# A change to a kernel

A Trainium2 kernel in raw Bass. Each change is traced through the code before it is run; then its result is given, and at the end why.

## The inputs

From the reference program:

~~~python
D_MODEL = 1024
BATCH = 1
SEQ = 512
DEPTH = 2
WIDTH_A = D_MODEL // 2
HEAD_DIM_A = 64
N_HEADS_A = WIDTH_A // HEAD_DIM_A
DILATED_BRANCHES = ((128, 1), (512, 4), (2048, 16))
ROPE_THETA = 10000.0
WIDTH_R = D_MODEL // 4
N_HEADS_R = 4
V_DIM_R = WIDTH_R // N_HEADS_R
QK_DIM_R = V_DIM_R // 2
RET_CHUNK = 128
WIDTH_G = D_MODEL // 4
N_HEADS_G = 4
V_DIM_G = WIDTH_G // N_HEADS_G
QK_DIM_G = V_DIM_G // 2
GLA_LOW_RANK = 16
GLA_TAU = 16.0
GLA_CHUNK = 64
MIX_WIDTH = WIDTH_A + WIDTH_R + WIDTH_G
PROJ_SIZES = (WIDTH_A, WIDTH_A, WIDTH_A,
              N_HEADS_R * QK_DIM_R, N_HEADS_R * QK_DIM_R, WIDTH_R, WIDTH_R,
              N_HEADS_G * QK_DIM_G, N_HEADS_G * QK_DIM_G, WIDTH_G, WIDTH_G, GLA_LOW_RANK)
PROJ_WIDTH = sum(PROJ_SIZES)
D_FF = 128 * ((8 * D_MODEL // 3 + 127) // 128)
CONV_WIDTH = 3
DEEPNORM_ALPHA = (2 * DEPTH) ** 0.25
DEEPNORM_BETA = (8 * DEPTH) ** -0.25
LN_EPS = 1e-5
HEAD_NORM_EPS = 1e-6
A_WIDTH = 512
A_CONV = 3
B_WIDTH = 512
def setup_inputs(seed=0):
    out = dict(first_inputs(seed))
    for name, value in second_inputs(seed + 1).items():
        if name != "x":
            out[name + "_2"] = value
    return out
def setup_inputs(seed=0):
    import zlib
    import numpy as np
    out = dict(_drawn_inputs(seed))
    spreads = {}
    factors = {'b_alpha': 5.006,
     'mix_scale': 3.635,
     'conv_b': 4.278,
     'ab_conv_b_bias_2': 5.798,
     'ab_ln_g_2': 2.968,
     'ab_ln_b_2': 7.905,
     'diff_lam_2': 2.88,
     'diff_norm_g_2': 3.28,
     'moe_br_g_2': 37.185,
     'moe_br_e_2': 21.751}
    for name, (base, spread) in spreads.items():
        noise = np.random.default_rng([zlib.crc32(name.encode()), seed]).standard_normal(out[name].shape)
        drawn = base * np.exp(spread * noise) if base else spread * noise
        out[name] = jnp.asarray(drawn.astype(out[name].dtype))
    for name, factor in factors.items():
        out[name] = (out[name] * factor).astype(out[name].dtype)
    return out
~~~

## The kernel

This version passes the check below. Parts that the changes do not touch are left out, as marked.

~~~python
from contextlib import ExitStack
import numpy as np
import concourse.bass as bass
from concourse import mybir
F32 = mybir.dt.float32
I32 = mybir.dt.int32
F32R = mybir.dt.float32r
ALU = mybir.AluOpType
ACT = mybir.ActivationFunctionType
AX_X = mybir.AxisListType.X
P = 128
SEQ = 512
D = 1024
DEPTH = 2
TT = SEQ // P
KD = D // P
BANK = 512
HEADS_A, HD_A = 8, 64
VHEAD = HD_A + 1
# ... lines 20 to 24 left out
LOW_RANK = 16
COL_QA, COL_KA, COL_VA = 0, 512, 1024
COL_QR, COL_VR, COL_QG, COL_VG, COL_AG = 1536, 1792, 2304, 2560, 3072
PROJ = COL_AG + LOW_RANK
D_FF = P * ((8 * D // 3 + P - 1) // P)
FT = D_FF // P
# ... lines 31 to 37 left out
    half = dim // 2
# ... lines 39 to 45 left out
def constant_parts():
    parts = {}
# ... lines 48 to 64 left out
    kk = np.arange(P)[:, None]
# ... lines 66 to 74 left out
class Phase:
# ... lines 76 to 79 left out
    def sem(self, name):
        s = self.nc.alloc_semaphore(f"{self.name}_{name}")
        self.sems.append(s)
# ... lines 83 to 97 left out
    def link(self, ins):
        self.n += 1
        ins.then_inc(self.sem, 1)
        self.eng.wait_ge(self.sem, self.n)
def rounded(a):
    return a.bitcast(F32R)
def split_product(nc, out, st, mv, start, stop):
    nc.tensor.matmul(out, rounded(st[0]), rounded(mv[0]), start=start, stop=False)
    nc.tensor.matmul(out, rounded(st[0]), rounded(mv[1]), start=False, stop=False)
    return nc.tensor.matmul(out, rounded(st[1]), rounded(mv[0]), start=False, stop=stop)
class Weights:
    RING = 2
    SLOT = 2048
    def __init__(self, nc, G, name, loads):
        self.nc, self.G, self.loads = nc, G, loads
        sem = lambda n: nc.alloc_semaphore(f"{name}_{n}")
        self.loaded = [sem(f"w_loaded{r}") for r in range(self.RING)]
        self.high = sem("w_high")
        self.split = sem("w_split")
# ... lines 117 to 119 left out
    def load(self, eng, upto=None):
        while self.issued < min(upto or len(self.loads), len(self.loads)):
            s = self.issued
            if s >= self.RING:
                eng.wait_ge(self.split, s - self.RING + 1)
            raw = self.G["w_raw"][:, s % self.RING, :]
            for col, n, step, src in self.loads[s]:
                at = col % step
                to = raw[:, col - at:col - at + n * step].rearrange("p (k n) -> p k n", k=n)
                eng.dma_start(to[:, :, at:at + src.shape[2]], src).then_inc(self.loaded[s % self.RING], 16)
            self.issued += 1
    def then_prefetch(self, eng, following):
        eng.wait_ge(self.split, len(self.loads))
        following.load(eng, self.RING)
    def split_high(self, act, s, last_user):
        n, r = self.columns(s), s % self.RING
        act.wait_ge(self.loaded[r], self.loads_done(s))
        if s >= self.RING:
            act.wait_ge(*last_user(s - self.RING))
# ... lines 139 to 153 left out
    def split_slot(self, dve, s, last_user=None):
# ... lines 155 to 159 left out
        if s >= self.RING:
            dve.wait_ge(*(last_user(s - self.RING) if last_user else (self.used, s - self.RING + 1)))
# ... lines 162 to 164 left out
    def parts(self, s, col, n):
        return [self.G[w][:, s % self.RING, col:col + n] for w in ("w_high", "w_low")]
def k_slots(w, col, width, step=None, parts=2):
    n = KD // parts
    return [[(0, n, step or width, w(h * n * P, (h + 1) * n * P, col, col + width))] for h in range(parts)]
class Split:
    def __init__(self, nc, ph, G, turned, bank):
        self.nc, self.G, self.turned, self.bank = nc, G, turned, bank
        self.high, self.low = ph.sem("high_done"), ph.sem("low_done")
    def places(self, t, j):
        at = lambda a: a[:, 4 * j:4 * j + 4, t * P:(t + 1) * P]
        return self.bank(t, j)[:, :].rearrange("p (k n) -> p k n", k=4), at(self.G["XH"]), at(self.G["XL"])
    def high_part(self, act, t):
        for j in range(2):
            x, high, _ = self.places(t, j)
            act.wait_ge(self.turned, 2 * t + j + 1)
            self.nc.scalar.copy(rounded(high), x).then_inc(self.high, 1)
    def high_parts(self, act):
        for t in range(TT):
            self.high_part(act, t)
    def low_parts(self, dve, t):
        for j in range(2):
# ... lines 187 to 193 stand in the diff
        transposed = ph.sem("transposed")
        ones_set = ph.sem("ones_set")
        c_rows = ph.sb("c_rows", [KD, P])
        c_silu = ph.sb("c_silu", [KD, P])
# ... lines 198 to 201 left out
        X, ps, ident = G["X"], G["ps"], G["ident"]
        split = Split(nc, ph, G, transposed, lambda t, j: ps[2 * t + j])
        block = ph.block()
        @block.sync
        def _(sp):
# ... lines 207 to 212 stand in the diff
            nc.vector.memset(G["eps_ln"][:, :], LN_EPS).then_inc(ones_set, 1)
            nc.vector.memset(G["eps_norm"][:, :], NORM_EPS).then_inc(ones_set, 1)
            for t in range(TT):
                split.low_parts(dve, t)
            dve.wait_ge(c_turned, 1)
            nc.vector.tensor_copy(G["cond"][:, :], ps[0][:, 0:KD]).then_inc(c_copied, 1)
        @block.tensor
        def _(pe):
# ... lines 221 to 230 left out
            nc.tensor.transpose(ps[0][:, 0:KD], c_silu[:, :], ident[0:KD, 0:KD]).then_inc(c_turned, 1)
        @block.scalar
        def _(act):
            split.high_parts(act)
# ... lines 235 to 251 stand in the diff
    QG_JOB = next(i for i, j in enumerate(jobs) if j[3] == COL_QG)
# ... lines 253 to 259 stand in the diff
            return (S["QR"] if m == 0 else S["KR"])[:, :]
        return (S["QA"] if col == COL_QA else S["KA"])[:, m, :]
    def values(i):
        c, m, _, col = jobs[i]
        if col == COL_VA:
            return S["VA"][:, m, :].rearrange("p (h e) -> p h e", e=VHEAD)[:, :, 0:HD_A]
        return (S["VR"] if col == COL_VR else S["VG"])[:, m, :].rearrange("p (h e) -> p h e", e=64)
    with Phase(nc, f"project{l}") as ph:
# ... lines 268 to 271 left out
        low_rank, wal = S["scale"][0:LOW_RANK, 0:SEQ], S["scale"][0:LOW_RANK, SEQ:SEQ + P]
        bal = ph.sb("b_alpha", [P, 1])
# ... lines 274 to 286 left out
        z_done = ph.sem("z_done")
        act_step = ph.sem("act_step")
# ... lines 289 to 294 left out
        ps, XH, XL = G["ps"], G["XH"], G["XL"]
# ... lines 296 to 298 left out
        def _(sp):
            weights.load(sp, 2)
            sp.dma_start(wal, G["d"]["w_alpha"][bass.ds(l, 1), :, :].rearrange("o r n -> (o r) n")).then_inc(alpha_loaded, 16)
            sp.dma_start(bal[:, :], G["d"]["b_alpha"][bass.ds(l, 1), :].rearrange("o p -> p o")).then_inc(alpha_loaded, 16)
            weights.load(sp, 4)
            sp.dma_start(G["consts"][:, :], G["d"]["consts"][:, :]).then_inc(consts_loaded, 16)
            weights.load(sp)
        @block.tensor
        def _(pe):
            def turn(r):
# ... lines 309 to 350 stand in the diff
            r = 0
            for i, (c, m, kind, col) in enumerate(jobs):
                if col == COL_QG:
                    break
                act.wait_ge(product_done, i + 1)
                u = ps[i % BANKS]
                if kind == ROPE:
# ... lines 358 to 362 left out
                elif col == COL_VA:
                    nc.scalar.copy(values(i), u[:, :].rearrange("p (h e) -> p h e", e=HD_A)).then_inc(evacuated, 1)
                elif col == COL_AG:
                    nc.scalar.copy(low_rank, u[0:LOW_RANK, :]).then_inc(evacuated, 1)
                else:
# ... lines 368 to 381 stand in the diff
                    nc.scalar.activation(rest[:, :], rest[:, :], ACT.Exp).then_inc(gates_ready, 1)
        @block.gpsimd
        def _(pool):
            pool.wait_ge(consts_loaded, 16)
            for r, i in enumerate(ropes):
                cos = G["c"]["cos_r" if jobs[i][3] == COL_QR else "cos_a"]
# ... lines 388 to 392 left out
        def _(dve):
# ... lines 394 to 396 left out
            def rope(r):
                i = ropes[r]
                sin = G["c"]["sin_r" if jobs[i][3] == COL_QR else "sin_a"]
                dve.wait_ge(rotated, r + 1)
                if r >= 2:
                    dve.wait_ge(rope_done, r - 1)
                V.tensor_tensor(sinp(r), ps[6 + r % 2][:, :], sin, ALU.mult).then_inc(sin_done, 1)
                dve.wait_ge(sin_done, r + 1)
                dve.wait_ge(cos_done, r + 1)
                V.tensor_tensor(rope_dest(i), sinp(r), cosp(r), ALU.add).then_inc(rope_done, 1)
            def centre(i):
                v = values(i)
                n = v.shape[1]
                dve.wait_ge(evacuated, i + 1)
                link(V.tensor_reduce(head_sums[:, 0:n, 0], v, AX_X, ALU.add))
                link(V.tensor_scalar(head_mean[:, 0:n, 0], head_sums[:, 0:n, 0], 1.0 / 64, None, ALU.mult))
                V.tensor_tensor(v, v, head_mean[:, 0:n, :].to_broadcast([P, n, 64]), ALU.subtract).then_inc(centred, 1)
            def decays():
                dve.wait_ge(act_step, 1)
                link(V.tensor_scalar(zm[:, :], z[:, :], 0.0, 1.0 / 16.0, ALU.min, ALU.mult))
                dve.wait_ge(ln_done, 1)
                link(V.scalar_tensor_tensor(la[:, :], zl[:, :], -1.0 / 16.0, zm[:, :], ALU.mult, ALU.add))
                V.tensor_tensor_scan(cum[:, :], G["c"]["chunk_keep"], la[:, :], 0.0, ALU.mult, ALU.add).then_inc(cum_done, 1)
# ... lines 420 to 440 stand in the diff
            V.scalar_tensor_tensor(S["QG"][:, :], ps[q % BANKS][:, :], QK_G ** -0.5, grow[:, :], ALU.mult, ALU.mult).then_inc(gated, 1)
            dve.wait_ge(product_done, k + 1)
            V.tensor_tensor(S["KG"][:, :], ps[k % BANKS][:, :], shrink[:, :], ALU.mult).then_inc(gated, 1)
            V.tensor_tensor(S["KGR"][:, :], ps[k % BANKS][:, :], rest[:, :], ALU.mult).then_inc(gated, 1)
def pair_values(V, k, h):
    return V[:, k, h * VHEAD:(h + 1) * VHEAD]
def dilated_phase(nc, l, G, S):
# ... lines 448 to 450 left out
    with Phase(nc, f"dilated{l}") as ph:
# ... lines 452 to 467 left out
        ps, ident = G["ps"], G["ident"]
# ... lines 469 to 501 left out
        def _(pe):
# ... lines 503 to 510 left out
            def turn(i):
                hp, t = units[i]
                for m in range(2):
                    pe.wait_ge(exp_done, 2 * i + m + 1)
                    if i >= 1:
                        pe.wait_ge(copied[m], i)
                    for k in range(t + 1):
                        last = nc.tensor.transpose(turn_bank(m)[:, k * P:(k + 1) * P], PR[:, 2 * (i % 2) + m, k * P:(k + 1) * P], ident)
                    last.then_inc(turned, 1)
# ... lines 520 to 539 left out
        def _(dve):
# ... lines 541 to 556 left out
            def finish(i):
                hp, t = units[i]
                dve.wait_ge(mixed, i + 1)
                both = mix_bank(i)[:, 0:2 * VHEAD].rearrange("p (h e) -> p h e", e=VHEAD)
                inv = inv_sum[:, i, :].rearrange("p (h o) -> p h o", o=1)
                nc.vector.reciprocal(inv, both[:, :, HD_A:VHEAD]).then_inc(inv_done, 1)
                dve.wait_ge(inv_done, i + 1)
                nc.vector.tensor_tensor(S["Y"][:, t, 2 * hp * HD_A:2 * (hp + 1) * HD_A].rearrange("p (h e) -> p h e", e=HD_A),
                                        both[:, :, 0:HD_A], inv.to_broadcast([P, 2, HD_A]), ALU.mult).then_inc(out_done, 1)
# ... lines 566 to 576 left out
        def _(act):
# ... lines 578 to 584 left out
            for i, (hp, t) in enumerate(units):
                n = (t + 1) * P
                for m in range(2):
# ... lines 588 to 591 left out
                    nc.scalar.activation(PR[:, 2 * (i % 2) + m, 0:n], SL[:, 2 * (i % 2) + m, 0:n], ACT.Exp, scale=-1.0,
                                         bias=neg_max[:, u:u + 1]).then_inc(exp_done, 1)
# ... lines 594 to 596 left out
def mix_phase(nc, l, G, S, next_weights):
# ... lines 598 to 600 left out
    with Phase(nc, f"mix{l}") as ph:
# ... lines 602 to 631 left out
        ps, ident, c, Y = G["ps"], G["ident"], G["c"], S["Y"]
# ... lines 633 to 639 left out
        split = Split(nc, ph, G, turned, turn_bank)
# ... lines 641 to 645 left out
        def _(pe):
# ... lines 647 to 677 left out
            def turn_rows(t):
                pe.wait_ge(normed, t + 1)
                for j in range(2):
                    for i in range(4):
                        k = 4 * j + i
                        last = nc.tensor.transpose(turn_bank(t, j)[:, i * P:(i + 1) * P], Y[:, t, k * P:(k + 1) * P], ident)
                    last.then_inc(turned, 1)
# ... lines 685 to 696 left out
            for n in range(CHUNKS_G):
                r = GLA_CHUNK * (n % 2)
                nc.tensor.matmul(kv_g_bank(n), kg_t[r:r + GLA_CHUNK, n // 2, :], S["VG"][r:r + GLA_CHUNK, n // 2, :],
# ... lines 700 to 709 stand in the diff
                if n >= 2:
                    act.wait_ge(summed, n - 1)
                nc.scalar.activation(squares[n % 2], a, ACT.Square).then_inc(squared, 1)
            def deviation(t):
                act.wait_ge(summed, TT + t + 1)
                nc.scalar.activation(std[:, t, :], S["square_sums"][:, t, :], ACT.Sqrt, scale=1.0 / 64, bias=G["eps_norm"][:, :]
# ... lines 716 to 724 left out
            next_weights.split_high(act, 0, None)
            for t in range(TT):
# ... lines 727 to 736 stand in the diff
                pool.wait_ge(squared, t + 1)
                nc.gpsimd.tensor_tensor(Y[:, t, 0:512], Y[:, t, 0:512], S["scale"][:, 0:512], ALU.mult).then_inc(scaled, 1)
        @block.vector
        def _(dve):
            V = nc.vector
            link = Chain(dve, dve_step).link
            def sum_squares(n):
                t, h = n % TT, HEADS_A * (n // TT)
                dve.wait_ge(squared, n + 1)
                V.tensor_reduce(S["square_sums"][:, t, h:h + HEADS_A], by_head(squares[n % 2]), AX_X, ALU.add).then_inc(summed, 1)
# ... lines 747 to 772 left out
            def norm(t):
                dve.wait_ge(std_done, t + 1)
                link(V.reciprocal(rstd[:, t, :], std[:, t, :]))
                dve.wait_ge(scaled, t + 1)
                dve.wait_ge(evacuated, t + 1)
                V.tensor_tensor(by_head(Y[:, t, :]), by_head(Y[:, t, :]),
                                rstd[:, t, :].rearrange("p (h o) -> p h o", o=1).to_broadcast([P, HN, 64]), ALU.mult).then_inc(normed, 1)
# ... lines 780 to 786 left out
            sum_squares(0)
            sum_squares(1)
# ... lines 789 to 793 left out
            sum_squares(2)
# ... lines 795 to 798 left out
            sum_squares(3)
            sum_squares(4)
# ... lines 801 to 818 stand in the diff
def row_weights(nc, name, w, KT, G):
    return Weights(nc, G, name, [[(0, ROW_TILES, D, w(k * P, (k + ROW_TILES) * P))] for k in range(0, KT, ROW_TILES)])
def layer_rows(w_dram, l):
    return lambda r0, r1: w_dram[bass.ds(l, 1), r0:r1, :].rearrange("o (k p) n -> p (o k) n", p=P)
def last_tiles(slots):
    a, b = slots - 2, slots - 1
    return [(a, 0), (a, 1), (b, 0), (a, 2), (b, 1), (a, 3), (b, 2), (b, 3)]
def row_products(nc, pe, ps, weights, acts, product_done):
    slots = len(weights.loads)
    def tile(s, t):
        for c in range(2):
            for k in range(ROW_TILES):
                last = split_product(nc, ps[2 * t + c][:, :], acts(s, k, slice(t * P, (t + 1) * P)),
# ... lines 832 to 844 left out
def output_norm_phase(nc, l, G, weights, g_dram, b_dram, next_weights):
    slots = len(weights.loads)
    with Phase(nc, f"mix_out{l}") as ph:
# ... lines 848 to 864 left out
        ps, X, XL, XH, ident = G["ps"], G["X"], G["XL"], G["XH"], G["ident"]
        split = Split(nc, ph, G, turned, lambda t, j: ps[2 * t + j])
# ... lines 867 to 886 left out
        def _(dve):
            chain = Chain(dve, dve_step)
# ... lines 889 to 896 left out
            def norm(t):
                dve.wait_ge(std_done, t + 1)
                chain.link(nc.vector.reciprocal(rstd[:, t:t + 1], std[:, t:t + 1]))
                nc.vector.tensor_scalar(X[:, t, :], X[:, t, :], mv[:, t, 0:1], rstd[:, t:t + 1], ALU.subtract, ALU.mult
                                        ).then_inc(normed, 1)
                dve.wait_ge(normed, t + 1)
                dve.wait_ge(rows_loaded, 32)
                nc.vector.tensor_tensor(X[:, t, :], X[:, t, :], g_row[:, :], ALU.mult).then_inc(scaled, 1)
# ... lines 905 to 914 left out
        def _(act):
            for t in range(TT):
                act.wait_ge(var_done, t + 1)
                nc.scalar.activation(std[:, t:t + 1], mv[:, t, 1:2], ACT.Sqrt, bias=G["eps_ln"][:, :]).then_inc(std_done, 1)
# ... lines 919 to 925 left out
def ffn_weights(nc, l, G):
    up = lambda c: G["d"]["w_up"][bass.ds(l, 1), :, c:c + P].rearrange("o (k p) n -> p (o k) n", p=P)
    down = layer_rows(G["d"]["w_down"], l)
    loads = [[(0, KD, P, up(j * P)), (KD * P, KD, P, up(D_FF + j * P))] for j in range(FT)]
# ... lines 930 to 936 left out
def ffn_phase(nc, l, G, weights, g_dram, b_dram, next_weights):
# ... lines 938 to 943 left out
    jobs = [(j, v) for j in range(FT) for v in range(2)]
    BANKS = 6
    with Phase(nc, f"ffn{l}") as ph:
# ... lines 947 to 994 left out
        ps, X, XH, XL, ident = G["ps"], G["X"], G["XH"], G["XL"], G["ident"]
        split = Split(nc, ph, G, turned, lambda t, j: ps[2 * t + j])
# ... lines 997 to 1043 left out
        def _(pe):
# ... lines 1045 to 1048 left out
            def sum_mod(g):
                pe.wait_ge(mod_added, KD * (g + 1))
# ... lines 1051 to 1059 left out
            for i, (j, v) in enumerate(jobs):
# ... lines 1061 to 1063 left out
                if i >= BANKS:
                    pe.wait_ge(conv_done, i - BANKS + 1)
# ... lines 1066 to 1069 left out
            def tile(s, t):
                toks = slice(t * P, (t + 1) * P)
# ... lines 1072 to 1101 left out
        def _(act):
# ... lines 1103 to 1119 left out
            for t in range(TT):
                act.wait_ge(var_done, t + 1)
                nc.scalar.activation(std[:, t:t + 1], mv[:, t, 1:2], ACT.Sqrt, bias=G["eps_ln"][:, :]).then_inc(std_done, 1)
            split.high_parts(act)
        @block.vector
        def _(dve):
            chain = Chain(dve, dve_step)
# ... lines 1127 to 1139 left out
            def norm(t):
                dve.wait_ge(std_done, t + 1)
                chain.link(nc.vector.reciprocal(rstd[:, t:t + 1], std[:, t:t + 1]))
                nc.vector.tensor_scalar(X[:, t, :], X[:, t, :], mv[:, t, 0:1], rstd[:, t:t + 1], ALU.subtract, ALU.mult
                                        ).then_inc(normed, 1)
                dve.wait_ge(normed, t + 1)
                dve.wait_ge(rows_loaded, 32)
                nc.vector.tensor_tensor(X[:, t, :], X[:, t, :], g_row, ALU.mult).then_inc(scaled, 1)
# ... lines 1148 to 1213 left out
    found, at = {}, 0
# ... lines 1215 to 1218 left out
def parts_room(nc, ctx, G, name):
    sb = lambda n, shape: ctx.enter_context(nc.sbuf_tensor(f"{name}_{n}", shape, F32))
    for n in ("XH", "XL"):
# ... lines 1222 to 1230 stand in the diff
            G["consts"] = sb("consts", list(d["consts"].shape))
            G["c"] = views(G["consts"], parts)
            S = {"Y": sb("mixed", [P, TT, D]), "square_sums": sb("square_sums", [P, TT, D // 64]), "scale": sb("mix_scale", [P, D]),
                 "gates": sb("gates", [P, TT, 512])}
            for n in ("VR", "VG"):
                S[n] = sb(n, [P, TT, 256])
            for n in ("QR", "KR", "QRD", "KRD", "QG", "KG", "KGR", "QGE", "QGO", "grow"):
                S[n] = sb(n, [P, SEQ])
            with ExitStack() as wide:
                for n, width in (("QA", SEQ), ("KA", SEQ), ("VA", HEADS_A * VHEAD)):
                    S[n] = wide.enter_context(nc.sbuf_tensor(f"{n}{l}", [P, 4, width], F32))
                project_phase(nc, l, G, S, project_next)
                dilated_phase(nc, l, G, S)
            mix_weights = row_weights(nc, f"mix_out{l}", layer_rows(d["w_out"], l), KD, G)
            mix_phase(nc, l, G, S, mix_weights)
        ffn = ffn_weights(nc, l, G)
        output_norm_phase(nc, l, G, mix_weights, d["ln1_g"], d["ln1_b"], ffn)
        project_next = project_weights(nc, l + 1, G) if l + 1 < DEPTH else None
        ffn_phase(nc, l, G, ffn, d["ln2_g"], d["ln2_b"], project_next)
# ... lines 1250 to 1255 left out
BUCKETS, MAX_DIST = 32, 128
# ... lines 1257 to 1278 left out
def table_steps():
    own = np.eye(BUCKETS)
# ... lines 1281 to 1285 left out
    parts = {}
# ... lines 1287 to 1300 left out
def norm_mod_phase(nc, name, G, g_dram, shift, scale, following=None, room=None, layer=None):
    with Phase(nc, name) as ph:
        gain = ph.sb("gain", [P, D])
        both = ph.sb("gain_scaled", [P, D])
# ... lines 1305 to 1320 left out
        ps, X = G["ps"], G["X"]
        split = Split(nc, ph, G, turned, lambda t, j: ps[2 * t + j])
# ... lines 1323 to 1334 left out
        def _(act):
# ... lines 1336 to 1340 left out
            nc.scalar.activation(std[:, :], ss[:, :], ACT.Sqrt, scale=1.0 / D, bias=G["eps_norm"][:, :]).then_inc(std_done, 1)
            split.high_parts(act)
        @block.vector
        def _(dve):
# ... lines 1345 to 1347 left out
            nc.vector.scalar_tensor_tensor(both[:, :], scale, 1.0, gain[:, :], ALU.add, ALU.mult).then_inc(gain_done, 1)
# ... lines 1349 to 1379 left out
CONV_JOBS = [job for m in range(4) for job in ((GLU, m), (VAL_B, m))]
CONV_JOBS += [job for m in range(4) for job in ((GATE_C, m), (X_A, m))]
CONV_JOBS += [(GATE_B, m) for m in range(4)]
def conv_weights(nc, G):
    w = lambda part, m: G["d"]["ab_w_in_2"][0, :, part * A_W + m * P:part * A_W + (m + 1) * P].rearrange("(k p) n -> p k n", p=P)
    out = lambda r0, r1: G["d"]["ab_w_out_2"][0, r0:r1, :].rearrange("(k p) n -> p k n", p=P)
    loads = [[(0, KD, P, w(*CONV_JOBS[i])), (KD * P, KD, P, w(*CONV_JOBS[i + 1]))] for i in range(0, len(CONV_JOBS), 2)]
    loads += [[(0, ROW_TILES, D, out(k * P, (k + ROW_TILES) * P))] for k in range(0, KD, ROW_TILES)]
    return Weights(nc, G, "conv_mix", loads)
def conv_mix_phase(nc, G, weights, gate, router):
    jobs = CONV_JOBS
    IN_SLOTS = len(jobs) // 2
    BANKS = 6
# ... lines 1393 to 1399 left out
    with Phase(nc, "conv_mix") as ph:
# ... lines 1401 to 1448 left out
        ps, X, XH, XL, ident = G["ps"], G["X"], G["XH"], G["XL"], G["ident"]
# ... lines 1450 to 1454 left out
        norm = NormRoute(nc, ph, G, router, two_rows(ca, 1), two_rows(ca, 1), two_rows(ca, 0),
# ... lines 1456 to 1548 left out
        def _(act):
# ... lines 1550 to 1557 left out
            def make_diag(m):
                if m > 1:
                    act.wait_ge(diag_used, m - 1)
                for n in range(PE_TAPS):
                    col = 4 * (own_taps(m) + n) + m
                    nc.scalar.activation(diag[:, n, :], ident, ACT.Copy, scale=taps_b[:, col:col + 1]).then_inc(diag_done, 1)
# ... lines 1564 to 1704 left out
    def load(self, sp, w, loaded):
        for name, c0, c1 in (("g", 0, GROUPS), ("e", GROUPS, self.COLS)):
            sp.dma_start(w[:, :, c0:c1], self.d[f"moe_wr_{name}_2"][self.i].rearrange("(k p) n -> p k n", p=P)).then_inc(loaded, 16)
            sp.dma_start(self.b[:, c0:c1], row_of(self.d[f"moe_br_{name}_2"][self.i:self.i + 1, :], c1 - c0)).then_inc(loaded, 16)
# ... lines 1709 to 1711 left out
        self.nc, self.G, self.router = nc, G, router
        self.gain, self.both, self.sq, self.rows, self.features = gain, both, squares, rows, features
# ... lines 1714 to 1756 left out
    def turn(self, pe, t):
        pe.wait_ge(self.shifted, t + 1)
        for j in range(2):
            for n in range(4):
                k = 4 * j + n
                last = self.nc.tensor.transpose(self.G["ps"][2 * t + j][:, n * P:(n + 1) * P], self.rows(t)[:, k * P:(k + 1) * P], self.G["ident"])
            last.then_inc(self.turned, 1)
# ... lines 1764 to 1773 left out
            last = self.nc.tensor.matmul(self.G["ps"][LOGIT_BANK][:, t * Router.COLS:(t + 1) * Router.COLS],
                                         self.features(k // 4)[:, k % 4, t * P:(t + 1) * P], self.w[:, k, :],
                                         start=(k == 0), stop=(k == KD - 1))
# ... lines 1777 to 1779 left out
        self.nc, self.G, self.router = nc, G, router
# ... lines 1781 to 1798 left out
        self.half, self.pairs = kept(1), kept(1)
# ... lines 1800 to 1806 left out
        self.fine, self.eq, self.val, self.both, self.base = [passing(TT, EXPERTS) for _ in range(5)]
# ... lines 1808 to 1815 left out
        self.step = ph.sem("router_step")
# ... lines 1817 to 1835 left out
        nc.tensor.matmul(self.RANK[:, 0:E], c2["before"], self.both[:, 0, :], start=True, stop=True, skip_group_check=True)
        nc.tensor.matmul(self.RANK[:, E:(TT + 1) * E], c2["ones"], flat(self.both[:, :, :]), start=True, stop=False, skip_group_check=True)
        nc.tensor.matmul(self.RANK[:, E:TT * E], c2["before"], flat(self.both[:, 1:TT, :]), start=False, stop=False, skip_group_check=True)
# ... lines 1839 to 1857 left out
        nc, G, c2 = self.nc, self.G, self.G["c2"]
        V = nc.vector
        self.chain = Chain(dve, self.step)
        link = self.chain.link
# ... lines 1862 to 1866 left out
        link(V.tensor_tensor(all3(self.L), G["ps"][LOGIT_BANK][:, 0:TT * Router.COLS].rearrange("p (t n) -> p t n", t=TT),
                             rows(self.router.b[:, :], Router.COLS), ALU.add))
# ... lines 1869 to 1936 left out
        V, G, link = self.nc.vector, self.G, self.chain.link
# ... lines 1938 to 1948 left out
        self.last, self.end = last, end
        self.parity = odd % 2
    def at(self, times, plus=0):
# ... lines 1952 to 1962 left out
    at = slice(block, block + 1) if isinstance(block, int) else bass.ds(block, 1)
# ... lines 1964 to 1982 left out
    step(Step(fewest, further, end=True))
UP_SLOTS, DOWN_SLOTS, PART_PLACES = 4, 2, 3
PLACES = UP_SLOTS + DOWN_SLOTS
KU = KD // 2
KDN = D_EXP // P // DOWN_SLOTS
class ExpertWeights:
    def __init__(self, nc, ctx, i, G):
# ... lines 1990 to 1992 left out
        self.own = 2 * PLACES - borrowed
# ... lines 1994 to 1996 left out
        self.loaded = [nc.alloc_semaphore(f"expert{i}_w_loaded{r}") for r in range(2 * PLACES)]
    def place(self, r):
        return self.raw[:, r, :] if r < self.own else self.more[:, r - self.own, :]
    def load(self, sp, r, parity, e):
        name = ("moe_w_gate_2", "moe_w_gate_2", "moe_w_up_2", "moe_w_up_2", "moe_w_down_2", "moe_w_down_2")[r]
        tiles = KU if r < UP_SLOTS else KDN
        k0 = r % 2 * tiles * P
        at = PLACES * parity + r
        sp.dma_start(self.place(at).rearrange("p (k n) -> p k n", k=tiles),
                     self.d[name][self.i, bass.ds(e, 1), k0:k0 + tiles * P, :].rearrange("o (k p) n -> p (o k) n", p=P)
                     ).then_inc(self.loaded[at], 16)
# ... lines 2008 to 2043 left out
        ps, ident, d = G["ps"], G["ident"], G["d"]
        chain = RouterChain(nc, ph, G, router, G["mod"][:, 4 * D:5 * D], y[:, :, :].rearrange("p r n -> p (r n)"), [x[:, :] for x in xg])
# ... lines 2046 to 2136 left out
            def turn_rows(e, half, first):
                n = 0 if first else e.at(2, 2)
                par = 0 if first else (e.parity + 1) % 2
                if half == 0:
                    pe.wait_ge(rows_loaded[par], 16 if first else e.halved(16, 3))
                if not first or half:
                    pe.wait_ge(x_low, n + half)
                for k in range(KU):
                    last = nc.tensor.transpose(ps[X_BANK][:, k * P:(k + 1) * P], xg[par][:, (KU * half + k) * P:(KU * half + k + 1) * P], ident)
                last.then_inc(rows_turned, 1)
# ... lines 2147 to 2294 left out
class Combine:
    def __init__(self, nc, ph, G, gate_row, rows, gate_on_pool, squares=None):
        self.nc, self.G, self.gate_row, self.rows = nc, G, gate_row, rows
# ... lines 2298 to 2319 left out
    def sum(self, dve, t):
        u = self.rows[1][:, t, :]
        dve.wait_ge(self.gathered[1][t], 16)
        dve.wait_ge(self.weighted, t + 1)
        self.nc.vector.scalar_tensor_tensor(u, u, self.G["gate"][:, 1, t:t + 1], self.rows[0][:, t, :], ALU.mult, ALU.add).then_inc(self.summed, 1)
        if t not in self.on_pool:
            dve.wait_ge(self.summed, t + 1)
            self.nc.vector.tensor_tensor(u, u, self.gate_row, ALU.mult).then_inc(self.gated_by_dve, 1)
# ... lines 2328 to 2331 left out
    def add(self, dve, t):
# ... lines 2333 to 2336 left out
        X = self.G["X"][:, t, :]
# ... lines 2338 to 2354 left out
def bias_norm_phase(nc, G, g_dram, shift, scale, following, layer):
# ... lines 2356 to 2358 left out
    PER, OUTS = 4, 3
    BANKS = 4
# ... lines 2361 to 2364 left out
    column = lambda p, half: 2 * PER * (p // PER) + PER * half + p % PER
# ... lines 2366 to 2378 left out
        both = ph.sb("gain_scaled", [P, D])
# ... lines 2380 to 2406 left out
        ps, c2, d, X = G["ps"], G["c2"], G["d"], G["X"]
        STEP_BANK = 3
        turn_bank = lambda t, j: ps[4 + (2 * t + j) % 4]
        split = Split(nc, ph, G, turned, turn_bank)
# ... lines 2411 to 2490 left out
            def turn_rows(t):
                pe.wait_ge(by_dve if t % 2 else by_pool, t // 2 + 1)
                for j in range(2):
                    if t >= 2:
                        pe.wait_ge(split.low, 2 * (t - 2) + j + 1)
                    for n in range(4):
                        k = 4 * j + n
                        last = nc.tensor.transpose(turn_bank(t, j)[:, n * P:(n + 1) * P], rows[:, t, k * P:(k + 1) * P], G["ident"])
                    last.then_inc(turned, 1)
# ... lines 2500 to 2589 left out
    SLOTS = 2
# ... lines 2591 to 2601 left out
        both = gain
# ... lines 2603 to 2616 left out
        split = Split(nc, ph, G, turned, turn_bank)
# ... lines 2618 to 2634 left out
        ps, XH, XL, d = G["ps"], G["XH"], G["XL"], G["d"]
# ... lines 2636 to 2665 left out
            def turn_rows(t):
                if t == 0:
                    pe.wait_ge(by_dve, 1)
                else:
                    pe.wait_ge(by_pool, t)
                for j in range(2):
                    if t >= 2:
                        pe.wait_ge(split.low, 2 * (t - 2) + j + 1)
                    for i in range(4):
                        k = 4 * j + i
                        last = nc.tensor.transpose(turn_bank(t, j)[:, i * P:(i + 1) * P], rows[:, t, k * P:(k + 1) * P], G["ident"])
                    last.then_inc(turned, 1)
# ... lines 2678 to 2846 left out
        bias = ph.sb("bias", [P, 3, 2, SEQ])
# ... lines 2848 to 2866 left out
        ps, ident = G["ps"], G["ident"]
# ... lines 2868 to 2897 left out
            def turn(i):
                for m in range(2):
                    pe.wait_ge(exp_done, 2 * i + m + 1)
                    if i >= 1:
                        pe.wait_ge(copied[m], i)
                    for k in range(TT):
                        last = nc.tensor.transpose(turn_bank(m)[:, k * P:(k + 1) * P], PR[:, i % 2, m, k * P:(k + 1) * P], ident)
                    last.then_inc(turned, 1)
# ... lines 2906 to 2983 left out
def differential_phase(nc, G, S):
# ... lines 2985 to 2987 left out
    with Phase(nc, "differential") as ph:
        bias = ph.sb("bias", [P, 4, SEQ])
# ... lines 2990 to 3028 left out
        ps, ident, d = G["ps"], G["ident"], G["d"]
# ... lines 3030 to 3032 left out
        def _(sp):
            sp.dma_start(lam[:, :, :], d["diff_lam_2"][0:1, :, :].to_broadcast([P, 4, HD_D])).then_inc(lam_loaded, 16)
            sp.dma_start(gain[:, :], row_of(d["diff_norm_g_2"][0:1, :], VW)).then_inc(lam_loaded, 16)
            for u, (h, t) in enumerate(units):
                if u >= 4:
                    sp.wait_ge(max_done, 2 * (u - 3))
                sp.dma_start(bias[:, u % 4, :], G["bias_dram"][(HEADS_C + h) * TT + t, :, :]).then_inc(bias_loaded[u % 4], 16)
# ... lines 3040 to 3064 left out
            def turn(u):
                pe.wait_ge(attn_done, u + 1)
                if u >= 2:
                    pe.wait_ge(turned_copied, u - 1)
                for k in range(TT):
                    last = nc.tensor.transpose(ps[4 + u % 2][:, k * P:(k + 1) * P], attn[:, u % 2, k * P:(k + 1) * P], ident)
                last.then_inc(turned, 1)
# ... lines 3072 to 3132 left out
        def _(act):
# ... lines 3134 to 3163 left out
            nc.scalar.activation(std[:, :], ss[:, :], ACT.Sqrt, scale=1.0 / VW, bias=G["eps_norm"][:, :]).then_inc(std_done, 1)
def attn_out_phase(nc, G, Y, weights, gate, room, router):
    with Phase(nc, "attn_out") as ph:
# ... lines 3167 to 3171 left out
        ps, X, XH, XL = G["ps"], G["X"], G["XH"], G["XL"]
        slots = len(weights.loads)
        split = Split(nc, ph, G, turned, lambda t, j: ps[2 * t + j])
        part, rows, features, gains = room
        norm = NormRoute(nc, ph, G, router, gains[:, 0:D], gains[:, D:2 * D], Y[:, 0, :], lambda t: rows[:, t, :],
# ... lines 3177 to 3186 left out
        def _(pe):
# ... lines 3188 to 3193 left out
            def tile(s, t):
                toks = slice(t * P, (t + 1) * P)
# ... lines 3196 to 3335 left out
def build(nc, d, parts, parts2):
    with ExitStack() as ctx:
        G = {"d": d}
        G["ps"] = [ctx.enter_context(nc.psum_tensor(f"bank{i}", [P, BANK], F32)) for i in range(8)]
# ... lines 3340 to 3343 left out
        G["cond"] = sb("cond", [P, KD])
        G["mod_dram"] = nc.dram_tensor("modulation_rows", [DEPTH, MOD], F32).ap()
        G["eps_ln"] = sb("eps_ln", [P, 1])
        G["eps_norm"] = sb("eps_norm", [P, 1])
# ... lines 3348 to 3355 stand in the diff
        G["slot_token"] = sb("slot_token", [P, BLOCKS], I32)
        G["gate"] = sb("gate", [P, TOP_E, TT])
# ... lines 3358 to 3376 left out
    parts, parts2 = constant_parts(), constant_parts_2()
# ... lines 3378 to 3390 left out
~~~

## The check

Each version is built for the chip and then run in the instruction-level simulator with its race detector on. The run must end, and the outputs must be finite and agree with the reference within bounds. A version can fail by a data race, a semaphore race, a deadlock, NaN or inf, wrong values, a read of memory that it has not written, or a refusal by the build. The simulator fills memory that was never written with NaN and refuses most reads of bytes that still belong to an earlier tile.

## Change 1, to the kernel above

~~~diff
--- before.py
+++ after.py
@@ -187,7 +187,7 @@
             x, high, low = self.places(t, j)
             dve.wait_ge(self.high, 2 * t + j + 1)
             self.nc.vector.tensor_tensor(rounded(low), x, high, ALU.subtract).then_inc(self.low, 1)
-def load_phase(nc, G):
+def load_phase(nc, G, first_weights):
     with Phase(nc, "load") as ph:
         ident_loaded = ph.sem("ident_loaded")
         x_loaded = ph.sem("x_loaded")
@@ -207,6 +207,7 @@
             sp.dma_start(ident, G["d"]["ident"][:, :]).then_inc(ident_loaded, 16)
             sp.dma_start(X[:, :, :], G["d"]["x"][0].rearrange("(t p) n -> p t n", p=P)).then_inc(x_loaded, 16)
             sp.dma_start(c_rows[:, :], G["d"]["c_2"][:, :].rearrange("o (k p) -> (o k) p", p=P)).then_inc(c_loaded, 16)
+            first_weights.load(sp, Weights.RING)
         @block.vector
         def _(dve):
             nc.vector.memset(G["ones_col"][:, :], 1.0).then_inc(ones_set, 1)
@@ -235,17 +236,31 @@
             act.wait_ge(c_loaded, 16)
             nc.scalar.activation(c_silu[:, :], c_rows[:, :], ACT.Silu).then_inc(c_silu_done, 1)
 FM, TM, ROPE = "feature-major", "token-major", "feature-major, rotated"
-PROJ_CHUNKS = [(COL_VA, 512, TM), (COL_AG, LOW_RANK, FM), (COL_QA, 512, ROPE), (COL_KA, 512, ROPE), (COL_QR, 256, ROPE),
-               (COL_VR, 512, TM), (COL_VG, 512, TM), (COL_QG, 256, FM)]
+PROJ_CHUNKS = [[(COL_VA, 512, TM)], [(COL_QA, 512, ROPE)], [(COL_QR, 256, ROPE), (COL_AG, LOW_RANK, FM)], [(COL_KA, 512, ROPE)],
+               [(COL_VR, 512, TM)], [(COL_VG, 512, TM)], [(COL_QG, 256, FM)]]
+PROJ_STEPS = [sum(max(width, P) for _, width, _ in chunk) for chunk in PROJ_CHUNKS]
 def project_weights(nc, l, G):
     w = lambda r0, r1, c0, c1: G["d"]["w_in"][bass.ds(l, 1), r0:r1, c0:c1].rearrange("o (k p) n -> p (o k) n", p=P)
-    return Weights(nc, G, f"project{l}", [s for col, width, _ in PROJ_CHUNKS
-                                        for s in k_slots(w, col, width, step=max(width, P))])
+    slots = []
+    for chunk, step in zip(PROJ_CHUNKS, PROJ_STEPS):
+        both = [k_slots(w, col, width, step=step) for col, width, _ in chunk]
+        for half in range(2):
+            at, loads = 0, []
+            for (col, width, _), own in zip(chunk, both):
+                (_, n, _, src), = own[half]
+                loads.append((at, n, step, src))
+                at += max(width, P)
+            slots.append(loads)
+    return Weights(nc, G, f"project{l}", slots)
 def project_phase(nc, l, G, S, weights):
-    jobs = []
-    for c, (col, width, kind) in enumerate(PROJ_CHUNKS):
-        for m in range(TT if kind == TM else -(-width // P)):
-            jobs.append((c, m, kind, col))
+    jobs, column = [], []
+    for c, chunk in enumerate(PROJ_CHUNKS):
+        at = 0
+        for col, width, kind in chunk:
+            for m in range(TT if kind == TM else -(-width // P)):
+                jobs.append((c, m, kind, col))
+                column.append(at + (0 if kind == TM else m * P))
+            at += max(width, P)
     of_chunk = [[i for i, j in enumerate(jobs) if j[0] == c] for c in range(len(PROJ_CHUNKS))]
     ropes = [i for i, j in enumerate(jobs) if j[2] == ROPE]
     AG_JOB = next(i for i, j in enumerate(jobs) if j[3] == COL_AG)
@@ -253,7 +268,23 @@
     BANKS = 6
     SLOTS = 2
     KS = KD // SLOTS
-    Z_AT = AG_JOB + 2
+    Z_BANK, Z_FREED = (AG_JOB - 1) % BANKS, AG_JOB - 1 + BANKS
+    Z_SLOT = SLOTS * jobs[AG_JOB][0] + SLOTS
+    VALUES_AT = {}
+    for i, job in enumerate(jobs):
+        if job[2] == TM:
+            first = SLOTS * job[0] + SLOTS + 1
+            VALUES_AT.setdefault(min(first + job[1] // 2, SLOTS * len(PROJ_CHUNKS) - 1), []).append(i)
+    turns, ropes_at = {}, {}
+    for r, i in enumerate(ropes):
+        c = jobs[i][0] + 1
+        while True:
+            spots = [(SLOTS * c + half, j) for half in range(SLOTS) for j in of_chunk[c] if (SLOTS * c + half, j) not in turns]
+            if spots:
+                break
+            c += 1
+        turns[spots[0]] = r
+        ropes_at.setdefault(min(spots[0][0] + 2, SLOTS * len(PROJ_CHUNKS) - 1), []).append(r)
     def rope_dest(i):
         c, m, _, col = jobs[i]
         if col == COL_QR:
@@ -309,42 +340,40 @@
                 i = ropes[r]
                 if r == 0:
                     pe.wait_ge(consts_loaded, 16)
-                if r == 1:
-                    pe.wait_ge(act_step, 1)
                 pe.wait_ge(evacuated, i + 1)
                 if r >= 2:
                     pe.wait_ge(sin_done, r - 1)
                 perm = G["c"]["perm_r" if jobs[i][3] == COL_QR else "perm_a"]
                 nc.tensor.matmul(ps[6 + r % 2][:, :], perm, raw(r), start=True, stop=True).then_inc(rotated, 1)
-            r = 0
-            for c, (col, width, kind) in enumerate(PROJ_CHUNKS):
+            for c, step in enumerate(PROJ_STEPS):
                 for half in range(SLOTS):
                     s = SLOTS * c + half
                     pe.wait_ge(weights.split, s + 1)
                     for i in of_chunk[c]:
-                        m = jobs[i][1]
+                        m, kind = jobs[i][1:3]
                         if half == 0 and i >= BANKS:
                             pe.wait_ge(evacuated, i - BANKS + 1)
+                            if i == Z_FREED:
+                                pe.wait_ge(act_step, 1)
                         for kk in range(KS):
                             k = half * KS + kk
                             if kind == TM:
                                 toks = slice(m * P, (m + 1) * P)
-                                last = split_product(nc, ps[i % BANKS][:, 0:width], (XH[:, k, toks], XL[:, k, toks]),
-                                                     weights.parts(s, kk * width, width), k == 0, k == KD - 1)
+                                last = split_product(nc, ps[i % BANKS][:, 0:step], (XH[:, k, toks], XL[:, k, toks]),
+                                                     weights.parts(s, kk * step, step), k == 0, k == KD - 1)
                             else:
-                                last = split_product(nc, ps[i % BANKS][:, :], weights.parts(s, kk * max(width, P) + m * P, P),
+                                last = split_product(nc, ps[i % BANKS][:, :], weights.parts(s, kk * step + column[i], P),
                                                      (XH[:, k, :], XL[:, k, :]), k == 0, k == KD - 1)
                         if half == SLOTS - 1:
                             last.then_inc(product_done, 1)
                         elif i == of_chunk[c][-1]:
                             last.then_inc(weights.used, 1)
-                        if half == 0 and i == Z_AT:
+                        if s == Z_SLOT and i == of_chunk[c][1]:
                             pe.wait_ge(alpha_loaded, 32)
                             pe.wait_ge(evacuated, AG_JOB + 1)
-                            nc.tensor.matmul(ps[7][:, :], wal, low_rank, start=True, stop=True).then_inc(z_done, 1)
-                        if r < len(ropes) and ropes[r] < of_chunk[c][0]:
-                            turn(r)
-                            r += 1
+                            nc.tensor.matmul(ps[Z_BANK][:, :], wal, low_rank, start=True, stop=True).then_inc(z_done, 1)
+                        if (s, i) in turns:
+                            turn(turns[s, i])
         @block.scalar
         def _(act):
             chain = Chain(act, act_step)
@@ -368,14 +397,14 @@
                     n = 0 if col == COL_VR else 256
                     nc.scalar.copy(values(i), u[:, 0:256].rearrange("p (h e) -> p h e", e=64))
                     nc.scalar.activation(S["gates"][:, m, n:n + 256], u[:, 256:512], ACT.Silu).then_inc(evacuated, 1)
-                if i == of_chunk[2][1]:
+                if i == AG_JOB:
                     act.wait_ge(z_done, 1)
                     act.wait_ge(alpha_loaded, 32)
-                    chain.link(nc.scalar.activation(z[:, :], ps[7][:, :], ACT.Identity, bias=bal[:, :]))
+                    chain.link(nc.scalar.activation(z[:, :], ps[Z_BANK][:, :], ACT.Identity, bias=bal[:, :]))
                     chain.link(nc.scalar.activation(za[:, :], z[:, :], ACT.Abs))
                     chain.link(nc.scalar.activation(ze[:, :], za[:, :], ACT.Exp, scale=-1.0))
                     nc.scalar.activation(zl[:, :], ze[:, :], ACT.Ln, bias=G["ones_col"][:, :]).then_inc(ln_done, 1)
-                if i == of_chunk[4][1]:
+                if i == of_chunk[3][-1]:
                     act.wait_ge(rest_done, 1)
                     nc.scalar.activation(grow[:, :], cum[:, :], ACT.Exp).then_inc(gates_ready, 1)
                     nc.scalar.activation(shrink[:, :], cum[:, :], ACT.Exp, scale=-1.0).then_inc(gates_ready, 1)
@@ -420,21 +449,16 @@
                 dve.wait_ge(cum_done, 1)
                 last = by_chunk(cum)[:, :, GLA_CHUNK - 1:GLA_CHUNK].to_broadcast([P, N_CHUNKS, GLA_CHUNK])
                 V.tensor_tensor(by_chunk(rest), last, by_chunk(cum), ALU.subtract).then_inc(rest_done, 1)
-            r = 0
             for s in range(len(weights.loads)):
                 weights.split_slot(dve, s, last_user)
                 if s == 4:
                     dve.wait_ge(consts_loaded, 16)
-                if s % SLOTS == 1 and s >= SLOTS + 1:
-                    c = s // SLOTS - 1
-                    if PROJ_CHUNKS[c][2] == TM:
-                        for i in of_chunk[c]:
-                            centre(i)
-                if s == 7:
+                for r in ropes_at.get(s, ()):
+                    rope(r)
+                if s == Z_SLOT + 2:
                     decays()
-                while r < len(ropes) and SLOTS * jobs[ropes[r]][0] + SLOTS + 1 <= s:
-                    rope(r)
-                    r += 1
+                for i in VALUES_AT.get(s, ()):
+                    centre(i)
             q, k = QG_JOB, QG_JOB + 1
             dve.wait_ge(gates_ready, 3)
             dve.wait_ge(product_done, q + 1)
@@ -700,10 +724,8 @@
                                  start=True, stop=True).then_inc(kv_g_done, 1)
             for t in range(TT):
                 out(t)
-                if t >= 2:
-                    turn_rows(t - 2)
-            turn_rows(2)
-            turn_rows(3)
+            for t in range(TT):
+                turn_rows(t)
         @block.scalar
         def _(act):
             def square(n, a):
@@ -727,10 +749,8 @@
                 act.wait_ge(mixed, t + 1)
                 square(TT + t, ps[t][:, :])
                 deviation(t)
-                if t >= 2:
-                    split.high_part(act, t - 2)
-            split.high_part(act, 2)
-            split.high_part(act, 3)
+            for t in range(TT):
+                split.high_part(act, t)
         @block.gpsimd
         def _(pool):
             for t in range(TT):
@@ -801,18 +821,18 @@
             evacuate(1)
             gated(5)
             gated(6)
+            sum_squares(5)
             norm(0)
-            sum_squares(5)
             evacuate(2)
+            sum_squares(6)
             norm(1)
-            sum_squares(6)
             evacuate(3)
+            sum_squares(7)
+            norm(2)
             split.low_parts(dve, 0)
-            norm(2)
-            sum_squares(7)
+            norm(3)
+            split.low_parts(dve, 1)
             next_weights.split_low_dve(dve, 0)
-            split.low_parts(dve, 1)
-            norm(3)
             split.low_parts(dve, 2)
             split.low_parts(dve, 3)
 ROW_TILES = Weights.SLOT // D
@@ -1222,9 +1242,8 @@
         G[n] = sb(n, [P, KD, SEQ])
     for n in ("w_raw", "w_high", "w_low"):
         G[n] = sb(n, [P, Weights.RING, Weights.SLOT])
-def first_block(nc, G, parts):
+def first_block(nc, G, parts, project_next):
     d = G["d"]
-    project_next = project_weights(nc, 0, G)
     for l in range(DEPTH):
         with ExitStack() as ctx:
             sb = lambda name, shape: ctx.enter_context(nc.sbuf_tensor(f"{name}{l}", shape, F32))
@@ -3348,8 +3367,9 @@
         G["y_dram"] = nc.dram_tensor("y_rows", [BLOCKS * P, D], F32).ap()
         with ExitStack() as first:
             parts_room(nc, first, G, "first")
-            load_phase(nc, G)
-            first_block(nc, G, parts)
+            project_first = project_weights(nc, 0, G)
+            load_phase(nc, G, project_first)
+            first_block(nc, G, parts, project_first)
         G["consts2"] = sb("consts2", list(d["consts2"].shape))
         G["c2"] = views(G["consts2"], parts2)
         G["mod"] = sb("modulation", [P, 6 * D])
~~~

### Trace

1. Hunks in order.
 - load_phase takes `first_weights` and issues slots 0 and 1 of `w_raw` on sync.
 - PROJ_CHUNKS is regrouped (AG joins QR). `project_weights` interleaves loads, and `jobs` gains `column`.
 - New tables are Z_BANK, Z_FREED, Z_SLOT, VALUES_AT, turns and ropes_at.
 - On the PE, `turn` loses its `act_step` wait. Products use `step`, z goes to Z_BANK, and turns follow the table.
 - On ACT, z moves to after AG_JOB and gates to after `of_chunk[3][-1]`.
 - DVE's ropes, decays and centres follow the tables.
 - The mix phase moves turn_rows, high_part, norm, sum_squares and low_parts.
 - `first_block` and `build` pass the first Weights object.

2. Prefetch. `load` has no wait for s < 2. `parts_room` allocates `w_raw` before `project_weights` and `load_phase`. Later `weights.load(sp, 2)` finds `issued` = 2 and issues nothing, and the splitter waits `loaded[r]`. The semaphores belong to the Weights object and not to the Phase. The lifetime is that of the other prefetches, and the wait on `loaded[r]` orders the reads.

3. Shapes. The chunks are VA, QA, QR+AG, KA, VR, VG, QG, with steps 512, 512, 384, 512, 512, 512, 256. Jobs are c0: 0-3, c1: 4-7, c2: 8, 9 (QR), 10 (AG), c3: 11-14, c4: 15-18, c5: 19-22, c6: 23, 24. That makes 14 slots. For c2 the loads are (0, 4, 384, 256 wide) and (256, 4, 384, 16 wide). `at = col % step` gives 0 and 256, and both land in columns 0 to 1536. AG's stationary slice is kk*384+256 to +384, of which 112 columns are not loaded in this slot. Slots 4 and 5 reuse raw rings 0 and 1, filled over all 2048 columns by slots 2 and 3, so those columns are finite, and only `u[0:LOW_RANK, :]` is read. `columns(s)` is left out.

4. Z bank. AG_JOB = 10, Z_BANK = 9 % 6 = 3, Z_FREED = 15, Z_SLOT = 6. The z matmul follows job 12 in slot 6, after `evacuated >= 11`, so job 9 (bank 3) has been read. Jobs 11-14 use banks 5, 0, 1, 2. Job 15 takes bank 3 after `evacuated >= 10` and `act_step >= 1`, the completion of ACT's read. This replaces the removed r == 1 wait, since bank 7 no longer holds z.

5. Tables. Ropes are r0-3 = jobs 4-7, r4-5 = jobs 8, 9, r6-9 = jobs 11-14.
 - Turns: r0 (4,8), r1 (4,9), r2 (4,10), r3 (5,8), r4 (6,11), r5 (6,12), r6 (8,15), r7 (8,16), r8 (8,17), r9 (8,18).
 - ropes_at, with s+2: slot 6 has r0, r1, r2; slot 7 has r3; slot 8 has r4, r5; slot 10 has r6 to r9.
 - VALUES_AT: slot 3 has 0, 1; slot 4 has 2, 3; slot 11 has 15, 16; slot 12 has 17, 18; slot 13 has 19-22.

6. Do the first turns come through? `turn(r)` for r >= 2 waits `pe.wait_ge(sin_done, r - 1)`. In slot 4, turn(0) and turn(1) need no sin. Job 10 is the last of the chunk, so its `last.then_inc(weights.used, 1)` precedes turn(2), which waits sin_done 1. DVE at slot 6 runs `split_slot(6)`, whose wait concerns slot 4 and is met by that increment, then rope(0), which raises sin_done to 1. turn(2) proceeds, and rope(1) and rope(2) follow. turn(3) in slot 5 needs sin_done 2, which is present. No cycle there.

7. Slots 6 to 8. turn(4) after job 11 needs sin_done 3, given by rope(2). turn(5) after job 12 needs sin_done 4, from rope(3) at DVE slot 7, whose split waits for slot 5's products (jobs 8-10), already issued. DVE slot 8 splits after slot 6's last use, then runs rope(4), rope(5) and decays. sin_done is now 6. z needs `evacuated >= 11`, and ACT gets there. The split of slot 9 waits for slot 7's users, which run.

8. PE slot 8, jobs 15-18. After job 15, turn(6) needs sin_done 5, which is met. After job 16, turn(7) needs 6, also met. After job 17, turn(8) needs sin_done 7. Who supplies the seventh? Only `V.tensor_tensor(sinp(r), ...).then_inc(sin_done, 1)` in rope(6). ropes_at puts rope(6) in slot 10, behind `weights.split_slot(dve, 10, last_user)` in the same iteration. DVE slot 9 has no ropes.

9. What does `split_slot(10)` wait for? The printed line is `if s >= self.RING: dve.wait_ge(*(last_user(s - self.RING) ...))`, so it waits for the last user of slot 8. The body of `last_user` is left out. Slot 8 is half 0 of chunk 4, and its only final signal is `elif i == of_chunk[c][-1]: last.then_inc(weights.used, 1)`, at i = 18, the fifth such increment. Job 18's slot-8 products follow turn(8) in PE program order. A product_done threshold for that chunk would lie later still.

10. The cycle: PE is at turn(8), waiting sin_done 7. DVE is before rope(6), waiting for slot 8's last use. That increment stands behind turn(8) on PE. Could another engine break it? The pool makes cos only, ACT evacuates only, and `sin_done` has no other source. In step 6 the third turn of the batch came after the chunk's last job, since chunk 2 has three jobs. Here chunk 4 has four, so the third comes one job too early. The removed DVE loop ran a chunk's ropes from the odd slot SLOTS*c+3, one slot sooner: for KA (c = 3) that is slot 9.

11. Mix phase, briefly. sum_squares(7) now precedes low_parts(0), which ACT's later high_part(0), behind deviation(3), requires. norm(2) now precedes low_parts(0), so `normed >= 3` no longer implies that turn_bank(0, j) was read. `turn_bank` is left out, so whether banks repeat cannot be told. This comes after the project phase in any case.

12. Weighing. The cycle in steps 8 to 10 occurs in layer 0's project phase on every schedule, ahead of anything in the mix phase. The remaining doubt is only the unseen body of `last_user`, which would have to ignore job 18's use of slot 8. The forecast is a deadlock, PE on sin_done and DVE on the slot's last use.

Verdict before the run: it deadlocks (chance of passing: 4 in 100).

### Result

The version deadlocked.

~~~text
DeadlockException: Deadlock detected!
simulate(): machine quiescent with 48 timeline(s) still parked — deadlock:
  core 0 I-1101: parked on SemWait { wait: SyncWait { sync_type: semaphore, id: 104, ant_name: Some("project0_w_used"), wait_mode: sem_ge_imm, wait_value: Some(5), wait_reg: None }, receive_overhead_ns: 7 }
  core 0 I-198: parked on SemWait { wait: SyncWait { sync_type: semaphore, id: 103, ant_name: Some("project0_w_split"), wait_mode: sem_ge_imm, wait_value: Some(11), wait_reg: None }, receive_overhead_ns: 0 }
  core 0 I-649: parked on SemWait { wait: SyncWait { sync_type: semaphore, id: 111, ant_name: Some("project0_sin_done"), wait_mode: sem_ge_imm, wait_value: Some(7), wait_reg: None }, receive_overhead_ns: 29 }
[cut]
~~~

## Trying a fix

Steps 8 to 10 found this: I-649, at project0_sin_done 7, is PE in turn(8); I-1101, at w_used 5, fits DVE before rope(6); I-198, at w_split 11, is likely the weight load for slot 12. The rest is cut. Step 11's unguarded turn_bank reuse is mended too.

~~~diff
--- before.py
+++ after.py
@@ -285,5 +285,5 @@
             c += 1
         turns[spots[0]] = r
-        ropes_at.setdefault(min(spots[0][0] + 2, SLOTS * len(PROJ_CHUNKS) - 1), []).append(r)
+        ropes_at.setdefault(min(spots[0][0] + 1, SLOTS * len(PROJ_CHUNKS) - 1), []).append(r)
     def rope_dest(i):
         c, m, _, col = jobs[i]
@@ -703,4 +703,6 @@
                 pe.wait_ge(normed, t + 1)
                 for j in range(2):
+                    if t >= 2:
+                        pe.wait_ge(split.low, 2 * (t - 2) + j + 1)
                     for i in range(4):
                         k = 4 * j + i
~~~

With + 1, DVE runs rope(6) to rope(9) in slot 9, whose split needs only slot 7's users, so sin_done 7 and 8 arrive before PE must finish slot 8. Other ropes also wait only for turns whose slot is already split. In the mix phase, low_parts(0) and low_parts(1) need only earlier turns, so the added waits close no cycle. The risk left is an unseen buffer alias or another hidden ordering fault. Chance of passing: 84 in 100.

The patched version passed the check.

The pass bears out `+ 1` as a cure: the ropes of a slot's turns now run before the split that needs that slot, so the change's one-slot slack is given up. Not run on a chip. "Unguarded turn_bank reuse" guessed at a left-out body; no run tested those waits alone. They may over-order and tie turns 2 and 3 to earlier low parts. "Need only earlier turns" is false: `dve.wait_ge(self.high, 2 * t + j + 1)` also needs the scalar queue's high parts. Those stand behind `deviation(3)`, which needs `out(3)` and `sum_squares(7)`; both come earlier in their queues, so the added waits still close no cycle. "Wait only for turns" omits `cos_done`.

## Why change 1 failed

The rule is in the code: an increment cannot come while its own queue waits ahead of it. Before the change, the loop test `SLOTS * jobs[ropes[r]][0] + SLOTS + 1 <= s` let a chunk's ropes run ahead of the split that needs the slot of their turns. These are semaphore waits in the kernel itself, so a chip would hang too (not run). The Trainium skill's page "Debugging Trainium Hangs" lists unsatisfiable waits as a cause.

The trace in hindsight. The forecast was right, and steps 8 to 10 decided it. One phrase in step 10 is false: "ACT evacuates only". The scalar queue also makes z and the gates; none of these raises `sin_done`, so the cycle stands. Step 9 rested on the left-out body of `last_user`; the message's wait on `w_used` settles that doubt. Step 11's doubt about `turn_bank` also rests on left-out lines. The patched version keeps that order of norm(2) and low_parts(0) but adds waits on `split.low`, so its pass does not settle whether the banks repeat.

To carry over. When work that waits on another engine is placed between the jobs of a slot, check that the increment it needs is not itself behind a wait for the signal that the slot's last job gives; count the items placed before that job against the depth of the buffer (here two).
